# A change to a kernel

A Trainium2 kernel in raw Bass. Each change is traced through the code before it is run; then its result is given, and at the end why.

## The inputs

From the reference program:

~~~python
D_MODEL = 2048
BATCH = 1
SEQ = 256
DEPTH = 1
SB_HEADS = 4
SB_HEAD_DIM = 256
SB_WIDTH = SB_HEADS * SB_HEAD_DIM
Q_BLOCK = 128
K_BLOCK = 128
GM_GROUPS = 4
GM_CHUNK = 128
GM_WIDTH = 512
GM_GROUP_DIM = GM_WIDTH // GM_GROUPS
S5_WIDTH = 512
S5_GROUP_DIM = 16
S5_GROUPS = S5_WIDTH // S5_GROUP_DIM
S5_STATE = 64
S5_DT_MIN = 1e-3
S5_DT_MAX = 1e-1
N_BRANCH = 3
MEM_LEN = 256
X_HEADS = 4
X_HEAD_DIM = 128
X_WIDTH = X_HEADS * X_HEAD_DIM
FFN_HIDDEN = ((8 * D_MODEL + 3 * 256 - 1) // (3 * 256)) * 256
RMS_EPS = 1e-6
OFF_Q = SB_WIDTH
OFF_K = OFF_Q + SB_WIDTH
OFF_V = OFF_K + SB_WIDTH
OFF_GM = OFF_V + 2 * GM_WIDTH
OFF_S5 = OFF_GM + S5_WIDTH
N_IN = OFF_S5 + N_BRANCH * D_MODEL
kernel_name = "hybrid_sb_gmlp_s5_gated_block"
~~~

The reference program's inputs, by name, type and shape:

~~~text
x: float32 [1, 256, 2048]
mem: float32 [1, 256, 2048]
mix_pre_gain: float32 [1, 2048]
mix_post_gain: float32 [1, 2048]
w_in: float32 [1, 2048, 10752]
gm_v_gain: float32 [1, 512]
gm_w_s: float32 [1, 4, 128, 128]
gm_b_s: float32 [1, 4, 128]
s5_lam_re: float32 [1, 32, 64]
s5_lam_im: float32 [1, 32, 64]
s5_log_dt: float32 [1, 32]
s5_b_re: float32 [1, 32, 64, 16]
s5_b_im: float32 [1, 32, 64, 16]
s5_c_re: float32 [1, 32, 16, 64]
s5_c_im: float32 [1, 32, 16, 64]
s5_d: float32 [1, 512]
s5_w_glu: float32 [1, 512, 1024]
w_br_a: float32 [1, 1024, 2048]
w_br_b: float32 [1, 512, 2048]
w_br_c: float32 [1, 512, 2048]
w_out: float32 [1, 2048, 2048]
xattn_pre_gain: float32 [1, 2048]
xattn_post_gain: float32 [1, 2048]
mem_gain: float32 [1, 2048]
w_xq: float32 [1, 2048, 512]
w_xkv: float32 [1, 2048, 1024]
w_xo: float32 [1, 512, 2048]
ffn_pre_gain: float32 [1, 2048]
ffn_post_gain: float32 [1, 2048]
w_ffn_in: float32 [1, 2048, 11264]
w_ffn_out: float32 [1, 5632, 2048]
~~~

## The kernel

This version passes the check below. Parts that the changes do not touch are left out, as marked.

~~~python
from contextlib import ExitStack
import math
import concourse.bass as bass
from concourse import mybir
F32 = mybir.dt.float32
F32R = mybir.dt.float32r
ACT = mybir.ActivationFunctionType
ALU = mybir.AluOpType
AX = mybir.AxisListType
P = 128
HALVES = 2
SEQ = P * HALVES
D = 2048
NC = 512
KT = D // P
UK = 2
RING = 4
CU = KT // UK
HEADS, HDIM = 4, 256
GROUPS, GCHUNK = 4, 128
S5_PAIRS, S5_TILES = 16, 4
STATE, GCH = 64, 16
XHEADS, XDIM = 4, 128
FFN = 5632
OFF_GATES = 3072 + 1024 + 512
OFF_S5 = 3072 + 1024
EPS = 1e-6
U_S5, U_PRE, U_PROJ, U_MID, U_GLU, U_GATE = 0, 8, 24, 88, 104, 108
U_BR, U_OUT, U_MK, U_XQ, U_MV = 172, 204, 236, 244, 252
U_XO, U_FI, U_FO, U_END = 260, 268, 444, 532
G_S5, G_PRE, G_PROJ, G_MID, G_GLU, G_GATE, G_BR, G_OUT, G_MK, G_XQ, G_MV, G_XO, G_FI, G_FO = (
    0, 1, 3, 11, 13, 15, 23, 35, 39, 40, 41, 42, 46, 68)
T_X, T_GLU, T_BR, T_MEM, T_X1, T_X2, T_FFN = 0, 8, 10, 18, 26, 34, 42
N_X, N_GM, N_Y1, N_MEM, N_X1, N_Y2, N_X2, N_Y3 = range(8)
C_MIX, C_XAT, C_MEM, C_FFN, C_LRE, C_LIM, C_LDT, C_D, C_BS, C_END = 0, 16, 32, 48, 64, 80, 96, 112, 116, 120
# ... lines 36 to 43 left out
        self.engine, self.sem, self.count, self.offset = engine, sem, 0, 0
# ... lines 45 to 54 left out
def trunk(nc, x, mem, mix_pre_gain, mix_post_gain, w_in, gm_v_gain, gm_w_s, gm_b_s,
# ... lines 56 to 58 left out
    with ExitStack() as ctx:
# ... lines 60 to 65 left out
        def sem(name):
            return ctx.enter_context(nc.semaphore(name))
# ... lines 68 to 70 left out
        xT_hi = at("xT_hi", 48, [KT, SEQ], F32R)
        xT_lo = at("xT_lo", 64, [KT, SEQ], F32R)
# ... lines 73 to 76 left out
        ycT_hi = at("ycT_hi", 96, [4, SEQ], F32R)
        ycT_lo = at("ycT_lo", 100, [4, SEQ], F32R)
        gT_hi = at("gT_hi", 112, [4, SEQ], F32R)
        gT_lo = at("gT_lo", 116, [4, SEQ], F32R)
# ... lines 81 to 83 left out
        yc = at("yc", 128, [HALVES, NC])
        gates = at("gates", 132, [12, HALVES, NC])
# ... lines 86 to 96 left out
        rows = at("rows", 192, [P])
# ... lines 98 to 109 left out
        sig_g = at("sig_g", 132, [HALVES, NC])
# ... lines 111 to 124 left out
        xres = at("xres", 180, [HALVES, D])
        mg = at("mg", 196, [HALVES, NC])
        mt = at("mt", 200, [NC])
        mT_hi = at("mT_hi", 80, [KT, SEQ], F32R)
        mT_lo = at("mT_lo", 96, [KT, SEQ], F32R)
        mq = at("mq", 112, [HALVES, NC])
        yg = at("yg", 116, [HALVES, D])
        post_gain = at("post_gain", 132, [D])
        k_tok = at("k_tok", 140, [HALVES, XHEADS, XDIM])
        v_tok = at("v_tok", 144, [HALVES, XHEADS, XDIM])
        q_tok = at("q_tok", 148, [HALVES, XHEADS, XDIM])
        kxT = at("kxT", 152, [XHEADS, SEQ])
        qxT = at("qxT", 156, [XHEADS, SEQ])
        prob = at("prob", 160, [XHEADS, HALVES, SEQ])
        pT = at("pT", 168, [XHEADS, 2, SEQ])
        oT_hi = at("oT_hi", 176, [XHEADS, SEQ], F32R)
        oT_lo = at("oT_lo", 196, [XHEADS, SEQ], F32R)
        xsm = at("xsm", 200, [4, XHEADS * HALVES])
        hT_hi = at("hT_hi", 80, [FFN // P, SEQ], F32R)
        hT_lo = at("hT_lo", 124, [FFN // P, SEQ], F32R)
        silu_g = at("silu_g", 168, [HALVES, NC])
        hb = at("hb", 172, [HALVES, NC])
        yg3 = at("yg3", 48, [HALVES, D])
        post_gain3 = at("post_gain3", 64, [D])
        junk = at("junk", 202.5, [NC])
        ident = at("ident", 204.5, [P])
# ... lines 151 to 157 left out
        rstd = at("rstd", 207.6875, [8, HALVES])
        halfpi = at("halfpi", 207.75, [1])
        scrap = at("scrap", 207.78125, [4])
        acc = ps("acc", [P, HALVES, NC])
# ... lines 162 to 168 stand in the diff
        acc_taken = [sem("acc0_taken"), sem("acc1_taken")]
        turned, turn_hi, turn_lo = sem("turned"), sem("turn_hi"), sem("turn_lo")
        inv_ready, rstd_ready = sem("inv_ready"), sem("rstd_ready")
        act_own, dve_own, pool_own = sem("act_own"), sem("dve_own"), sem("pool_own")
        x_landed = [sem(f"x_landed{i}") for i in range(4)]
        gain_row_landed, rows_landed, ldt_spread = sem("gain_row_landed"), sem("rows_landed"), sem("ldt_spread")
# ... lines 175 to 181 left out
        s5_x, s5_y, s5_ysb, s5_gelu, gT_hi_ready, gT_ready = (
# ... lines 183 to 190 left out
        ws_landed, ws_turned, wsT_ready, mixed_done, yb_ready, yb_turned, yb_hi, yb_lo = (
            sem("ws_landed"), sem("ws_turned"), sem("wsT_ready"), sem("mixed_done"), sem("yb_ready"),
            sem("yb_turned"), sem("yb_hi"), sem("yb_lo"))
        mg_ready, xres_landed, gain_landed, mq_landed, mq_squared = (
            sem("mg_ready"), sem("xres_landed"), sem("gain_landed"), sem("mq_landed"), sem("mq_squared"))
        squared, x1_ready, x2_ready = sem("squared"), sem("x1_ready"), sem("x2_ready")
        k_turned, kx_ready, q_turned, qx_ready = sem("k_turned"), sem("kx_ready"), sem("q_turned"), sem("qx_ready")
# ... lines 198 to 205 stand in the diff
        w_in_k, w_glu_k, wa_k, wb_k, wc_k = (kview(w[0]) for w in (w_in, s5_w_glu, w_br_a, w_br_b, w_br_c))
        w_out_k, w_xq_k, w_xkv_k, w_xo_k = (kview(w[0]) for w in (w_out, w_xq, w_xkv, w_xo))
        w_fi_k, w_fo_k = kview(w_ffn_in[0]), kview(w_ffn_out[0])
# ... lines 209 to 212 left out
        def _(sp_):
# ... lines 214 to 217 left out
            def load_chunk(u, j0, w, col, units, k0=0):
                for j in range(units):
                    load(u + j0 + j, (j0 + j) % RING,
                         w[:, k0 + UK * j:k0 + UK * (j + 1), bass.ds(col, NC)])
            def load_x(n):
                sp_.dma_start(x_tok[:, :, n * NC:(n + 1) * NC], x_v[:, :, n * NC:(n + 1) * NC]).then_inc(x_landed[n], 16)
            load_x(0)
            load_chunk(U_S5, 0, w_in_k, OFF_S5, 1)
            load_x(1)
            load_chunk(U_S5, 1, w_in_k, OFF_S5, 1, UK)
# ... lines 228 to 234 stand in the diff
                for c in range(2):
                    load_chunk(i * 16 + U_PROJ, CU * c, w_in_k, i * (2 * NC) + c * NC, CU)
            for c in range(2):
# ... lines 238 to 254 left out
            with sp_.Fori(0, 11) as i:
                load_chunk(i * 16 + U_FI, 0, w_fi_k, i * NC, CU)
                load_chunk(i * 16 + U_FI, CU, w_fi_k, i * NC + FFN, CU)
            with sp_.Fori(0, 2) as i:
# ... lines 259 to 265 stand in the diff
        def _(pool):
            own = Chain(pool, pool_own)
# ... lines 268 to 295 left out
            for k in range(7):
                L = 1 << k
# ... lines 298 to 346 left out
            g.dma_start(post_gain[:], mix_post_gain[0:1].to_broadcast([P, D])).then_inc(gain_landed, 16)
# ... lines 348 to 350 left out
            for h in range(HALVES):
                pool.wait_ge(acc_taken[h], G_OUT + 4)
# ... lines 353 to 358 stand in the diff
            a_ = nc.scalar
            def r_of(n, h):
                return rstd[:, n, h:h + 1]
            def split(ub, qb, j):
# ... lines 363 to 365 left out
                act.wait_ge(w_landed[j % RING], (qb + j // RING + 1) * 16)
                if not isinstance(u, int) or u >= RING:
                    act.wait_ge(unit_used, u - (RING - 1))
                a_.activation(w_hi[:, j % RING], raw[:, j % RING], ACT.Copy).then_inc(hi_ready, 1)
            def wait_acc(h, g, u_last):
                if h == 0:
# ... lines 372 to 381 stand in the diff
                    a_.activation(d, src, func, scale=r_of(norm, h) if norm is not None else 1.0).then_inc(acc_taken[h], 1)
            def square(g, u_last, n, col, before, b=0):
                for h in range(HALVES):
                    wait_acc(h, g, u_last)
                    a_.activation(junk[:], bank(b, h), ACT.Square,
                                  accum_out=ss[:, n % 4, h, bass.ds(col, 1)]).then_inc(squared, 1)
# ... lines 388 to 393 left out
            def turn_hi_parts(t, dst, k0, gain=None):
                for b in range(2):
                    act.wait_ge(turned, t + b + 1)
                    if gain is None:
                        last = a_.activation(dst[:, bass.ds(k0 + 2 * b, 2)].rearrange("p k t -> p (k t)"), tr[:, b], ACT.Copy)
                    else:
                        for k in range(2):
                            last = a_.activation(dst[:, bass.ds(k0 + (2 * b + k), 1)].rearrange("p k t -> p (k t)"),
                                                 tr[:, b, k * SEQ:(k + 1) * SEQ], ACT.Copy,
                                                 scale=cols[:, bass.ds(k0 + (gain + 2 * b + k), 1)])
                    last.then_inc(turn_hi, 1)
            def root(n, k):
                act.wait_ge(inv_ready, k + 1)
                a_.activation(rstd[:, n], inv[:, n], ACT.Sqrt).then_inc(rstd_ready, 1)
# ... lines 408 to 421 stand in the diff
            a_.activation(cols[:, 0:KT], side[:, 0, 0:KT], ACT.Copy).then_inc(cols_ready, 1)
            act.wait_ge(cols_ready, 1)
            turn_hi_parts(T_X, xT_hi, 0, C_MIX)
# ... lines 425 to 429 left out
            for j in range(CU):
# ... lines 431 to 442 left out
                if j == 5:
# ... lines 444 to 447 left out
                    a_.activation(sinA[:], ang[:], ACT.Sin).then_inc(prm_sin, 1)
                if j == 6:
                    root(N_X, 0)
                if j == 7:
                    act.wait_ge(rstd_ready, 1)
# ... lines 453 to 467 stand in the diff
                    if j == 0:
                        act.wait_ge(s5_turned, i + 1)
                        a_.activation(uB[:].rearrange("p a b -> p (a b)"), side[:, 0], ACT.Copy).then_inc(s5_uB, 1)
# ... lines 471 to 480 left out
            def gelu_step(j):
# ... lines 482 to 490 left out
                if j == 3:
                    root(N_GM, 1)
            gate_chunks(U_MID, U_MID // RING, G_MID, 10, 2, gelu_step)
            for j in range(4):
# ... lines 495 to 501 stand in the diff
                own.enter(i, 0, 2)
                def head_step(j):
                    if j == 1:
                        act.wait_ge(qk_turned, i + 1)
                        a_.activation(qT[:].rearrange("p a b -> p (a b)"), side[:, 0], ACT.Copy).then_inc(qT_ready, 1)
# ... lines 507 to 513 left out
                    if j == 10:
                        act.wait_ge(yb_turned, i + 1)
                        a_.activation(ybT_hi[:, bass.ds(i, 1)].rearrange("p k t -> p (k t)"), side[:, 1, SEQ:], ACT.Copy).then_inc(yb_hi, 1)
                    if j == 9:
                        act.wait_ge(lw_ready, i + 1)
                        a_.activation(wz[:], zm[:], ACT.Exp).then_inc(w_exp, 1)
                    if j == 13:
                        act.wait_ge(ya_done, i + 1)
# ... lines 522 to 533 stand in the diff
                branches(i, True)
            preload(1, ACT.Sqrt)
# ... lines 536 to 559 left out
            for j in range(CU):
                if j < 4:
                    square_quarter(N_X1, j, 10 + 2 * j)
                if j == 2:
                    act.wait_ge(k_turned, 1)
                    a_.activation(kxT[:, 0:2].rearrange("p a b -> p (a b)"), side[:, 0], ACT.Copy).then_inc(kx_ready, 1)
                if j == 5:
# ... lines 567 to 573 stand in the diff
                    for h in range(HALVES):
                        c = hd * HALVES + h
                        last = a_.activation(prob[:, hd, h], side[:, hd, h * SEQ:(h + 1) * SEQ], ACT.Exp,
# ... lines 577 to 597 stand in the diff
                split(U_MV, U_MV // RING, j + RING)
# ... lines 599 to 608 stand in the diff
                    if first and j in (0, 2):
                        turn_hi_parts(T_X2 + 4 + j, xT_hi, 8 + 2 * j, C_FFN)
                    if first and 1 <= j < 5:
# ... lines 612 to 616 left out
                    if j == 7:
                        if first:
                            act.wait_ge(rstd_ready, 7)
                        for h in range(HALVES):
                            wait_acc(h, i * 2 + G_FI, ub + j)
                            a_.activation(silu_g[:, h], acc[:, h], ACT.Silu, scale=r_of(N_X2, h)).then_inc(acc_taken[h], 1)
                    split(ub, qb, j + RING)
# ... lines 624 to 637 stand in the diff
            v_ = nc.vector
            def split(ub, j):
                u = ub + j
# ... lines 641 to 650 left out
            def turn_lo_parts(t, dst_hi, dst_lo, k0, gain=None, k0_gain=None):
                for b in range(2):
                    dve.wait_ge(turn_hi, t + b + 1)
                    if gain is None:
                        ks = bass.ds(k0 + 2 * b, 2)
                        last = v_.tensor_tensor(dst_lo[:, ks].rearrange("p k t -> p (k t)"), tr[:, b],
                                                dst_hi[:, ks].rearrange("p k t -> p (k t)").bitcast(F32), ALU.subtract)
                    else:
                        for k in range(2):
                            ks = bass.ds(k0 + (2 * b + k), 1)
                            last = v_.scalar_tensor_tensor(
                                dst_lo[:, ks].rearrange("p k t -> p (k t)"), tr[:, b, k * SEQ:(k + 1) * SEQ],
                                cols[:, bass.ds(k0 + (gain + 2 * b + k), 1)],
                                dst_hi[:, ks].rearrange("p k t -> p (k t)").bitcast(F32), ALU.mult, ALU.subtract)
                    last.then_inc(turn_lo, 1)
            def inverse(n, width, squares):
                if squares:
                    dve.wait_ge(squared, squares)
                parts = 1 if n == N_GM else 4
# ... lines 670 to 682 stand in the diff
                last.then_inc(ready, 1)
            turn_lo_parts(T_X, xT_hi, xT_lo, 0, C_MIX)
# ... lines 685 to 687 left out
            dve.wait_ge(rows_landed, 16 * 8)
# ... lines 689 to 849 left out
            with dve.Fori(0, 4) as i:
                own.enter(i, 0, 2)
                ub = i * 16 + U_GATE
                for j in range(16):
# ... lines 854 to 883 left out
                    if j == 14:
                        dve.wait_ge(ya_hi, i + 1)
                        k2 = bass.ds(i * 2, 2)
                        v_.tensor_tensor(yaT_lo[:, k2].rearrange("p k t -> p (k t)"), side[:, 2],
# ... lines 888 to 899 stand in the diff
                            wait_acc(h, i * 3 + (G_BR + br), ub + j)
                            if br == 0 and h == 0:
                                dve.wait_ge(acc_taken[1], G_BR)
                            gate = gates[:, bass.ds(i + 4 * br, 1), h].rearrange("p o n -> p (o n)")
                            if br == 0:
                                v_.tensor_tensor(mg[:, h], bank(br, h), gate, ALU.mult).then_inc(acc_taken[h], 1)
                            else:
                                v_.tensor_tensor(mt[:], bank(br, h), gate, ALU.mult).then_inc(acc_taken[h], 1)
                                dve.wait_ge(acc_taken[h], i * 3 + (G_BR + br + 1))
                                last = v_.tensor_tensor(mg[:, h], mg[:, h], mt[:], ALU.add)
# ... lines 910 to 920 left out
            for n in range(4):
                for j in range(CU):
                    if n == 0 and j == 2:
                        turn_lo_parts(T_BR + 6, xT_hi, xT_lo, 12)
                    if j == 4:
# ... lines 926 to 940 stand in the diff
                    dve.wait_ge(mq_squared, 4)
                    inverse(N_MEM, D, 0)
                split(U_MK, j + RING)
            for j in range(CU):
# ... lines 945 to 947 left out
                if j == 4:
                    inverse(N_X1, D, 18)
# ... lines 950 to 973 stand in the diff
                                         oT_hi[:, 2 * b:2 * b + 2].rearrange("p a b -> p (a b)").bitcast(F32), ALU.subtract).then_inc(xo_lo, 1)
                split(U_MV, j + RING)
            for j in range(8):
# ... lines 977 to 995 stand in the diff
                        inverse(N_X2, D, 34)
                    if not first and j == 3:
                        turn_lo_parts(i * 2 + (T_FFN - 2), hT_hi, hT_lo, i * 4 - 4)
                    if j == 15:
                        if first:
                            dve.wait_ge(rstd_ready, 7)
                        for h in range(HALVES):
                            wait_acc(h, i * 2 + (G_FI + 1), ub + j)
                            dve.wait_ge(acc_taken[h], i * 2 + (G_FI + 1))
                            last = v_.scalar_tensor_tensor(hb[:, h], bank(1, h), rstd[:, N_X2, h:h + 1], silu_g[:, h],
                                                           ALU.mult, ALU.mult)
                            last.then_inc(acc_taken[h], 1)
                    split(ub, j + RING)
# ... lines 1009 to 1026 stand in the diff
                for j in range(units):
                    s = (j0 + j) % RING
                    pe.wait_ge(lo_ready, ub + (j0 + j + 1))
                    for h in range(HALVES):
                        if first and j == 0 and lag:
                            pe.wait_ge(acc_taken[h], g + (1 - lag))
                        tok = slice(h * P, (h + 1) * P)
                        for k in range(UK):
                            kt = k0 + UK * j + k
                            begin, end = first and j == 0 and k == 0, last and j == units - 1 and k == UK - 1
                            pe.matmul(bank(b, h), hi[:, kt, tok], w_hi[:, s, k], start=begin, stop=False)
                            pe.matmul(bank(b, h), hi[:, kt, tok], w_lo[:, s, k], start=False, stop=False)
                            mm = pe.matmul(bank(b, h), lo[:, kt, tok], w_hi[:, s, k], start=False, stop=end)
                        if h == 0 and last and j == units - 1:
                            mm.then_inc(acc0_full, 1)
                    mm.then_inc(unit_used, 1)
                    if side_step is not None:
                        side_step(j0 + j)
            def turn(t, src):
                for b in range(2):
                    if not isinstance(t, int) or t + b >= 2:
                        pe.wait_ge(turn_lo, t + (b - 1))
                    for k in range(2):
                        for h in range(HALVES):
                            c = (2 * b + k) * P
                            tt = pe.transpose(tr[:, b, k * SEQ + h * P:k * SEQ + (h + 1) * P], src[:, h, c:c + P], ident[:])
                    tt.then_inc(turned, 1)
# ... lines 1054 to 1070 left out
            s5_units(3, 1)
            x_turn(3)
            s5_units(4, 1)
# ... lines 1074 to 1080 stand in the diff
                        pe.wait_ge(s5_staged, i + 1)
                        for h in range(HALVES):
                            pe.transpose(side[:, 0, h * P:(h + 1) * P], u_st[:, h], ident[:])
                        for r in range(2):
                            pe.transpose(side[:, 0, SEQ + r * P:SEQ + (r + 1) * P], B_st[:, r].rearrange("p q c -> p (q c)"), ident[:])
                            tt = pe.transpose(tr[:, 0, r * P:(r + 1) * P], C_st[:, r], ident[:])
# ... lines 1087 to 1095 left out
                    if j == 15:
                        pe.wait_ge(s5_x, i + 1)
                        for r, part in enumerate((m1, v_im)):
                            for q in range(4):
                                rws = slice(32 * q, 32 * q + 32)
                                mm = pe.matmul(tr[rws, 1, 0:SEQ], Cp[:, r, rws], part[:, q], start=(r == 0), stop=(r == 1))
                        mm.then_inc(s5_y, 1)
# ... lines 1103 to 1112 stand in the diff
                        pe.wait_ge(qkv_staged, i + 1)
                        for dst, src in ((0, q_st), (1, k_st)):
                            for dc in range(2):
                                for h in range(HALVES):
                                    tt = pe.transpose(side[:, dst, dc * SEQ + h * P:dc * SEQ + (h + 1) * P], src[:, dc, h], ident[:])
# ... lines 1118 to 1140 left out
                    if j == 9:
                        pe.wait_ge(yb_ready, i + 1)
                        for h in range(HALVES):
                            tt = pe.transpose(side[:, 1, SEQ + h * P:SEQ + (h + 1) * P], yb[:, h], ident[:])
                        tt.then_inc(yb_turned, 1)
                    if j == 12:
                        pe.wait_ge(wz_ready, i + 1)
                        for dc in range(2):
                            pe.matmul(side[:, 2, dc * SEQ:(dc + 1) * SEQ], v_st[:, dc, 0], wz[:, 0:SEQ], start=True, stop=False)
# ... lines 1150 to 1162 stand in the diff
                if not before:
                    pe.wait_ge(turn_lo, T_GLU + 2)
                chunk(ub, 6, i * 3 + (G_BR + 2), 2, ycT_hi, ycT_lo, b=2, lag=3)
# ... lines 1166 to 1188 left out
            def heads_turned(src, done):
                for b in range(2):
                    for hd in range(2 * b, 2 * b + 2):
                        for h in range(HALVES):
                            c = (hd % 2) * SEQ + h * P
                            tt = pe.transpose(side[:, b, c:c + P], src[:, h, hd], ident[:])
                    tt.then_inc(done, 1)
            pe.wait_ge(turn_lo, T_MEM + 8)
            chunk(U_MK, 0, G_MK, CU, mT_hi, mT_lo, x1_step, lag=2)
            def k_step(j):
                if j == 1:
# ... lines 1200 to 1207 stand in the diff
                        pe.wait_ge(acc_taken[h], G_XQ + 1)
                    pe.wait_ge(kx_ready, 2)
                    heads_turned(q_tok, q_turned)
                if j == 2:
                    pe.wait_ge(qx_ready, 2)
                    for hd in range(XHEADS):
# ... lines 1214 to 1227 stand in the diff
            for hd in range(XHEADS):
                for m in range(2):
# ... lines 1230 to 1238 stand in the diff
            x2_turn(0)
            x2_turn(1)
            for n in range(4):
                pe.wait_ge(turn_lo, T_X2 + 2 * n + 2)
# ... lines 1243 to 1245 left out
            def ffn_in(i, first):
                def step(j):
                    if j == 2:
                        for h in range(HALVES):
                            pe.wait_ge(acc_taken[h], i * 2 + G_FI)
                        turn(i * 2 + (T_FFN - 2), hb[:])
                if not first:
                    chunk(i * 16 + U_FI, 0, i * 2 + G_FI, CU, xT_hi, xT_lo, step, lag=2)
                chunk(i * 16 + U_FI, CU, i * 2 + (G_FI + 1), CU, xT_hi, xT_lo, b=1, lag=2)
# ... lines 1255 to 1267 stand in the diff
        "mem_gain", "w_xq", "w_xkv", "w_xo", "ffn_pre_gain", "ffn_post_gain", "w_ffn_in", "w_ffn_out"]
def kernel(**inputs):
    import numpy as _np
# ... lines 1271 to 1283 left out
~~~

## The check

Each version is built for the chip and then run in the instruction-level simulator with its race detector on. The run must end, and the outputs must be finite and agree with the reference within bounds. A version can fail by a data race, a semaphore race, a deadlock, NaN or inf, wrong values, a read of memory that it has not written, or a refusal by the build. The simulator fills memory that was never written with NaN and refuses most reads of bytes that still belong to an earlier tile.

## Change 1, to the kernel above

~~~diff
--- before.py
+++ after.py
@@ -162,7 +162,7 @@
         side = ps("side", [P, 4, NC])
         tr = ps("tr", [P, 2, NC])
         def bank(b, h):
-            return acc[:, h] if b == 0 else side[:, 2 * (b - 1) + h]
+            return acc[:, h] if b == 0 else tr[:, h] if b == 3 else side[:, 2 * (b - 1) + h]
         w_landed = [sem(f"w_landed{i}") for i in range(RING)]
         hi_ready, lo_ready, unit_used = sem("hi_ready"), sem("lo_ready"), sem("unit_used")
         acc0_full = sem("acc0_full")
@@ -198,8 +198,8 @@
         xz_done, xmax_ready, xexp_done, xp_ready, p_turned, pT_ready, xo_done, xo_hi, xo_lo = (
             sem("xz_done"), sem("xmax_ready"), sem("xexp_done"), sem("xp_ready"), sem("p_turned"),
             sem("pT_ready"), sem("xo_done"), sem("xo_hi"), sem("xo_lo"))
-        silu_ready, hb_ready, out_ready, out_landed = (
-            sem("silu_ready"), sem("hb_ready"), sem("out_ready"), sem("out_landed"))
+        silu_ready, hb_ready, y3_scaled, out_ready, out1_ready, out_landed = (
+            sem("silu_ready"), sem("hb_ready"), sem("y3_scaled"), sem("out_ready"), sem("out1_ready"), sem("out_landed"))
         block = ctx.enter_context(nc.Block())
         def kview(w):
             return w.rearrange("(k p) n -> p k n", p=P)
@@ -228,7 +228,16 @@
             load_x(2)
             load_chunk(U_S5, 2, w_in_k, OFF_S5, 1, 2 * UK)
             load_x(3)
-            load_chunk(U_S5, 3, w_in_k, OFF_S5, CU - 3, 3 * UK)
+            load_chunk(U_S5, 3, w_in_k, OFF_S5, 1, 3 * UK)
+            sp_.dma_start(junk[C_LDT:C_LDT + S5_PAIRS, 0:2], s5_log_dt[0].rearrange("(q e) -> q e", e=2)).then_inc(rows_landed, 16)
+            for r0, v in ((C_LRE, s5_lam_re), (C_LIM, s5_lam_im)):
+                sp_.dma_start(rows[r0:r0 + S5_PAIRS, :].rearrange("q (e n) -> q e n", e=2),
+                              v[0].rearrange("(q e) n -> q e n", e=2)).then_inc(rows_landed, 16)
+            for r0, v in ((C_XAT, xattn_pre_gain), (C_MEM, mem_gain), (C_FFN, ffn_pre_gain)):
+                sp_.dma_start(rows[r0:r0 + KT, :], v[0].rearrange("(k p) -> k p", p=P)).then_inc(rows_landed, 16)
+            sp_.dma_start(rows[C_D:C_D + 4, :], s5_d[0].rearrange("(k p) -> k p", p=P)).then_inc(rows_landed, 16)
+            sp_.dma_start(rows[C_BS:C_BS + 4, :], gm_b_s[0]).then_inc(rows_landed, 16)
+            load_chunk(U_S5, 4, w_in_k, OFF_S5, CU - 4, 4 * UK)
             for c in range(2):
                 load_chunk(U_PRE, CU * c, w_in_k, OFF_GATES + (8 + c) * NC, CU)
             with sp_.Fori(0, 4) as i:
@@ -259,7 +268,9 @@
                 for c in range(2):
                     load_chunk(i * 44 + U_FO, 22 * c, w_fo_k, i * (2 * NC) + c * NC, 22)
             for n in range(4):
-                sp_.wait_ge(out_ready, n + 1)
+                sp_.wait_ge(out_ready, n + 2)
+                if n:
+                    sp_.wait_ge(out1_ready, n)
                 sp_.dma_start(out_v[:, :, n * NC:(n + 1) * NC], xres[:, :, n * NC:(n + 1) * NC]).then_inc(out_landed, 16)
             sp_.wait_ge(out_landed, 64)
         @block.gpsimd
@@ -353,6 +364,10 @@
             g.dma_start(post_gain[:], xattn_post_gain[0:1].to_broadcast([P, D])).then_inc(gain_landed, 16)
             pool.wait_ge(unit_used, U_FO)
             g.dma_start(post_gain3[:], ffn_post_gain[0:1].to_broadcast([P, D])).then_inc(gain_landed, 16)
+            for n in range(1, 4):
+                pool.wait_ge(y3_scaled, n)
+                q = slice(n * NC, (n + 1) * NC)
+                g.tensor_tensor(xres[:, 1, q], xres[:, 1, q], yg3[:, 1, q], ALU.add).then_inc(out1_ready, 1)
         @block.scalar
         def _(act):
             own = Chain(act, act_own)
@@ -372,10 +387,10 @@
                     act.wait_ge(acc0_full, g + 1)
                 else:
                     act.wait_ge(unit_used, u_last + 1)
-            def take(g, u_last, dst, func, norm=None):
+            def take(g, u_last, dst, func, norm=None, b=0):
                 for h in range(HALVES):
                     wait_acc(h, g, u_last)
-                    src = acc[:, h]
+                    src = bank(b, h)
                     d = dst(h)
                     if len(d.shape) == 3:
                         src = src.rearrange("p (b c) -> p b c", c=P)
@@ -408,14 +423,6 @@
             def preload(k, func):
                 a_.activation(scrap[:, k:k + 1], halfpi[:], func)
             act.dma_start(rows[C_MIX:C_MIX + KT, :], mix_pre_gain[0].rearrange("(k p) -> k p", p=P)).then_inc(gain_row_landed, 16)
-            act.dma_start(junk[C_LDT:C_LDT + S5_PAIRS, 0:2], s5_log_dt[0].rearrange("(q e) -> q e", e=2)).then_inc(rows_landed, 16)
-            for r0, v in ((C_LRE, s5_lam_re), (C_LIM, s5_lam_im)):
-                act.dma_start(rows[r0:r0 + S5_PAIRS, :].rearrange("q (e n) -> q e n", e=2),
-                              v[0].rearrange("(q e) n -> q e n", e=2)).then_inc(rows_landed, 16)
-            for r0, v in ((C_XAT, xattn_pre_gain), (C_MEM, mem_gain), (C_FFN, ffn_pre_gain)):
-                act.dma_start(rows[r0:r0 + KT, :], v[0].rearrange("(k p) -> k p", p=P)).then_inc(rows_landed, 16)
-            act.dma_start(rows[C_D:C_D + 4, :], s5_d[0].rearrange("(k p) -> k p", p=P)).then_inc(rows_landed, 16)
-            act.dma_start(rows[C_BS:C_BS + 4, :], gm_b_s[0]).then_inc(rows_landed, 16)
             act.wait_ge(const_ready, 1)
             preload(0, ACT.Exp)
             act.wait_ge(cols_turned, 1)
@@ -453,15 +460,15 @@
                     take(G_S5, U_S5 + j, lambda h: s5u[:, :, h, :], ACT.Copy, N_X)
                 split(U_S5, 0, j + RING)
             act.dma_start(vgain[:], gm_v_gain[0:1].to_broadcast([P, NC])).then_inc(vgain_landed, 16)
-            def gate_chunks(ub, qb, g, slot, n, step):
+            def gate_chunks(ub, qb, g, slot, n, step, accs=(0, 3)):
                 for j in range(CU * n):
                     step(j)
                     if j % CU == CU - 1:
                         c = j // CU
                         take(g + c, ub + j,
-                             lambda h: gates[:, bass.ds(slot + c, 1), h, :].rearrange("p o n -> p (o n)"), ACT.Sigmoid, N_X)
+                             lambda h: gates[:, bass.ds(slot + c, 1), h, :].rearrange("p o n -> p (o n)"), ACT.Sigmoid, N_X, accs[c])
                     split(ub, qb, j + RING)
-            gate_chunks(U_PRE, U_PRE // RING, G_PRE, 8, 2, lambda j: None)
+            gate_chunks(U_PRE, U_PRE // RING, G_PRE, 8, 2, lambda j: None, (3, 0))
             with act.Fori(0, 4) as i:
                 ub, qb = i * 16 + U_PROJ, i * 4 + U_PROJ // RING
                 for j in range(16):
@@ -495,7 +502,7 @@
                 if j == 1:
                     take(G_GLU, U_GLU + j, lambda h: yc[:, h], ACT.Copy)
                 if j == 3:
-                    take(G_GLU + 1, U_GLU + j, lambda h: sig_g[:, h], ACT.Sigmoid)
+                    take(G_GLU + 1, U_GLU + j, lambda h: sig_g[:, h], ACT.Sigmoid, None, 3)
                 split(U_GLU, U_GLU // RING, j + RING)
             act.wait_ge(yc_ready, 1)
             with act.Fori(0, 4) as i:
@@ -522,12 +529,14 @@
                         a_.activation(yaT_hi[:, bass.ds(i * 2, 2)].rearrange("p k t -> p (k t)"), side[:, 2], ACT.Copy).then_inc(ya_hi, 1)
                 gate_chunks(i * 16 + U_GATE, i * 4 + U_GATE // RING, i * 2 + G_GATE, i * 2, 2, head_step)
                 own.leave(4)
-            turn_hi_parts(T_GLU, ycT_hi, 0)
             def branches(i, before):
                 ub, qb = i * 8 + U_BR, i * 2 + U_BR // RING
                 for j in range(8):
-                    if j == 1 and before:
-                        turn_hi_parts(i * 2 + (T_BR - 2), xT_hi, i * 4 - 4)
+                    if j == 1:
+                        if before:
+                            turn_hi_parts(i * 2 + (T_BR - 2), xT_hi, i * 4 - 4)
+                        else:
+                            turn_hi_parts(T_GLU, ycT_hi, 0)
                     split(ub, qb, j + RING)
             branches(0, False)
             with act.Fori(1, 4) as i:
@@ -567,7 +576,7 @@
                     root(N_X1, 4)
                 if j == 7:
                     act.wait_ge(rstd_ready, 5)
-                    take(G_XQ, U_XQ + j, lambda h: q_tok[:, h].rearrange("p a b -> p (a b)"), ACT.Copy, N_X1)
+                    take(G_XQ, U_XQ + j, lambda h: q_tok[:, h].rearrange("p a b -> p (a b)"), ACT.Copy, N_X1, 2)
                 split(U_XQ, U_XQ // RING, j + RING)
             def exps(heads):
                 for hd in heads:
@@ -577,21 +586,22 @@
                                              scale=XDIM ** -0.5, bias=xsm[:, 1, c:c + 1], accum_out=xsm[:, 2, c:c + 1])
                     last.then_inc(xexp_done, 1)
             for j in range(CU):
-                if j == 1:
+                if j == 0:
                     act.wait_ge(q_turned, 1)
                     a_.activation(qxT[:, 0:2].rearrange("p a b -> p (a b)"), side[:, 0], ACT.Copy).then_inc(qx_ready, 1)
-                if j == 4:
+                if j == 3:
                     act.wait_ge(xmax_ready, 1)
                     exps((0, 1))
+                if j == 4:
+                    exps((2, 3))
                 if j == 5:
-                    exps((2, 3))
+                    preload(2, ACT.Sqrt)
                 if j == 6:
-                    preload(2, ACT.Sqrt)
-                if j == 7:
-                    take(G_MV, U_MV + j, lambda h: v_tok[:, h].rearrange("p a b -> p (a b)"), ACT.Copy, N_MEM)
                     for hd in range(2):
                         act.wait_ge(p_turned, hd + 1)
                         a_.activation(pT[:, hd].rearrange("p a b -> p (a b)"), side[:, hd], ACT.Copy).then_inc(pT_ready, 1)
+                if j == 7:
+                    take(G_MV, U_MV + j, lambda h: v_tok[:, h].rearrange("p a b -> p (a b)"), ACT.Copy, N_MEM)
                     for b in range(2):
                         act.wait_ge(xo_done, b + 1)
                         a_.activation(oT_hi[:, 2 * b:2 * b + 2].rearrange("p a b -> p (a b)"), tr[:, b], ACT.Copy).then_inc(xo_hi, 1)
@@ -599,10 +609,11 @@
             for j in range(8):
                 if j % 2:
                     square(G_XO + j // 2, U_XO + j, N_Y2, j // 2, 18 + j - 1, j // 2 % 3)
+                if j == 7:
+                    root(N_Y2, 5)
+                    turn_hi_parts(T_X2, xT_hi, 0, C_FFN)
                 split(U_XO, U_XO // RING, j + RING)
-            root(N_Y2, 5)
-            for n in range(2):
-                turn_hi_parts(T_X2 + 2 * n, xT_hi, 4 * n, C_FFN)
+            turn_hi_parts(T_X2 + 2, xT_hi, 4, C_FFN)
             def ffn_in(i, first):
                 ub, qb = i * 16 + U_FI, i * 4 + U_FI // RING
                 for j in range(16):
@@ -624,14 +635,20 @@
             ffn_in(0, True)
             with act.Fori(1, 11) as i:
                 ffn_in(i, False)
-            turn_hi_parts(T_FFN + 20, hT_hi, 40)
             preload(3, ACT.Sqrt)
             for n in range(4):
                 for j in range(22 * n, 22 * n + 22):
+                    if j == 2:
+                        turn_hi_parts(T_FFN + 20, hT_hi, 40)
                     if j == 22 * n + 21:
                         square(G_FO + n, U_FO + j, N_Y3, n, 34 + 2 * n, n % 2)
                     split(U_FO, U_FO // RING, j + RING)
             root(N_Y3, 7)
+            act.wait_ge(rstd_ready, 8)
+            for n in range(1, 4):
+                act.wait_ge(acc_taken[1], G_FO + (n + 1))
+                q = slice(n * NC, (n + 1) * NC)
+                a_.activation(yg3[:, 1, q], yg3[:, 1, q], ACT.Copy, scale=r_of(N_Y3, 1)).then_inc(y3_scaled, 1)
         @block.vector
         def _(dve):
             own = Chain(dve, dve_own)
@@ -670,13 +687,17 @@
                 own.link(v_.tensor_reduce(inv[:, n], ss[:, n % 4, :, 0:parts], AX.X, ALU.add))
                 own.link(v_.tensor_scalar(inv[:, n], inv[:, n], 1.0 / width, EPS, ALU.mult, ALU.add))
                 v_.reciprocal(inv[:, n], inv[:, n]).then_inc(inv_ready, 1)
-            def gained(sq, dst, gain, col, b=0):
+            def gained(sq, dst, gain, col, b=0, norm=None):
                 for h in range(HALVES):
                     dve.wait_ge(squared, sq + h)
+                    if norm is not None and h == 1:
+                        inverse(norm, D, 0)
                     v_.tensor_tensor(dst[:, h, bass.ds(col, NC)], bank(b, h), gain[:, bass.ds(col, NC)],
                                      ALU.mult).then_inc(acc_taken[h], 1)
-            def residual(n, src, norm, ready):
+            def residual(n, src, norm, ready, g_end):
                 for h in range(HALVES):
+                    if n == 3:
+                        dve.wait_ge(acc_taken[h], g_end)
                     q = slice(n * NC, (n + 1) * NC)
                     last = v_.scalar_tensor_tensor(xres[:, h, q], src[:, h, q], rstd[:, norm, h:h + 1],
                                                    xres[:, h, q], ALU.mult, ALU.add)
@@ -888,12 +909,14 @@
                                          yaT_hi[:, k2].rearrange("p k t -> p (k t)").bitcast(F32), ALU.subtract).then_inc(ya_lo, 1)
                     split(ub, j + RING)
                 own.leave(4)
-            turn_lo_parts(T_GLU, ycT_hi, ycT_lo, 0)
             def branches(i, before):
                 ub = i * 8 + U_BR
                 for j in range(8):
-                    if j == 1 and before:
-                        turn_lo_parts(i * 2 + (T_BR - 2), xT_hi, xT_lo, i * 4 - 4)
+                    if j == 1:
+                        if before:
+                            turn_lo_parts(i * 2 + (T_BR - 2), xT_hi, xT_lo, i * 4 - 4)
+                        else:
+                            turn_lo_parts(T_GLU, ycT_hi, ycT_lo, 0)
                     if j in (3, 5, 7):
                         br = (j - 3) // 2
                         for h in range(HALVES):
@@ -926,15 +949,14 @@
                         turn_lo_parts(T_MEM + 2 * n, mT_hi, mT_lo, 4 * n, C_MEM)
                     if j == 7:
                         dve.wait_ge(gain_landed, 16)
-                        gained(2 * n + 3, yg, post_gain, n * NC, n % 2)
+                        gained(2 * n + 3, yg, post_gain, n * NC, n % 2, N_Y1 if n == 3 else None)
                     split(U_OUT, CU * n + j + RING)
-            inverse(N_Y1, D, 10)
             for j in range(CU):
                 if j == 0:
                     dve.wait_ge(rstd_ready, 3)
                     dve.wait_ge(xres_landed, 16)
                 if 1 <= j < 5:
-                    residual(j - 1, yg, N_Y1, x1_ready)
+                    residual(j - 1, yg, N_Y1, x1_ready, G_MK)
                 if 3 <= j < 7:
                     turn_lo_parts(T_X1 + 2 * (j - 3), xT_hi, xT_lo, 4 * (j - 3), C_XAT)
                 if j == 5:
@@ -950,24 +972,25 @@
                 split(U_XQ, j + RING)
             MX, NB, SUM, INV = range(4)
             for j in range(CU):
-                if j == 1:
+                if j == 0:
                     dve.wait_ge(q_turned, 2)
                     v_.tensor_copy(qxT[:, 2:4].rearrange("p a b -> p (a b)"), side[:, 1]).then_inc(qx_ready, 1)
-                if j == 3:
+                if j == 2:
                     dve.wait_ge(xz_done, 1)
                     own.link(v_.tensor_reduce(xsm[:, MX], side[:].rearrange("p a (h m) -> p (a h) m", h=2), AX.X, ALU.max))
                     v_.tensor_scalar(xsm[:, NB], xsm[:, MX], -(XDIM ** -0.5), None, ALU.mult).then_inc(xmax_ready, 1)
-                if j in (5, 6):
-                    for hd in (0, 1) if j == 5 else (2, 3):
+                if j in (4, 5):
+                    for hd in (0, 1) if j == 4 else (2, 3):
                         dve.wait_ge(xexp_done, hd + 1)
                         own.link(v_.reciprocal(xsm[:, INV, 2 * hd:2 * hd + 2], xsm[:, SUM, 2 * hd:2 * hd + 2]))
                         for h in range(HALVES):
                             last = v_.tensor_scalar(prob[:, hd, h], prob[:, hd, h], xsm[:, INV, 2 * hd + h:2 * hd + h + 1], None, ALU.mult)
                         last.then_inc(xp_ready, 1)
-                if j == 7:
+                if j == 6:
                     for hd in range(2, 4):
                         dve.wait_ge(p_turned, hd + 1)
                         v_.tensor_copy(pT[:, hd].rearrange("p a b -> p (a b)"), side[:, hd]).then_inc(pT_ready, 1)
+                if j == 7:
                     for b in range(2):
                         dve.wait_ge(xo_hi, b + 1)
                         v_.tensor_tensor(oT_lo[:, 2 * b:2 * b + 2].rearrange("p a b -> p (a b)"), tr[:, b],
@@ -977,19 +1000,20 @@
                 if j % 2:
                     if j == 1:
                         dve.wait_ge(gain_landed, 32)
-                    gained(19 + 2 * (j // 2), yg, post_gain, (j // 2) * NC, j // 2 % 3)
+                    gained(19 + 2 * (j // 2), yg, post_gain, (j // 2) * NC, j // 2 % 3, N_Y2 if j == 7 else None)
+                if j == 7:
+                    dve.wait_ge(rstd_ready, 6)
+                    residual(0, yg, N_Y2, x2_ready, G_XO + 4)
+                    residual(1, yg, N_Y2, x2_ready, G_XO + 4)
+                    turn_lo_parts(T_X2, xT_hi, xT_lo, 0, C_FFN)
                 split(U_XO, j + RING)
-            inverse(N_Y2, D, 26)
-            dve.wait_ge(rstd_ready, 6)
-            residual(0, yg, N_Y2, x2_ready)
-            for n in range(2):
-                residual(n + 1, yg, N_Y2, x2_ready)
-                turn_lo_parts(T_X2 + 2 * n, xT_hi, xT_lo, 4 * n, C_FFN)
+            residual(2, yg, N_Y2, x2_ready, G_XO + 4)
+            turn_lo_parts(T_X2 + 2, xT_hi, xT_lo, 4, C_FFN)
             def ffn_in(i, first):
                 ub = i * 16 + U_FI
                 for j in range(16):
                     if first and j == 0:
-                        residual(3, yg, N_Y2, x2_ready)
+                        residual(3, yg, N_Y2, x2_ready, G_XO + 4)
                     if first and j in (0, 2):
                         turn_lo_parts(T_X2 + 4 + j, xT_hi, xT_lo, 8 + 2 * j, C_FFN)
                     if first and j == 5:
@@ -1009,18 +1033,23 @@
             ffn_in(0, True)
             with dve.Fori(1, 11) as i:
                 ffn_in(i, False)
-            turn_lo_parts(T_FFN + 20, hT_hi, hT_lo, 40)
             for n in range(4):
                 for j in range(22 * n, 22 * n + 22):
+                    if j == 2:
+                        turn_lo_parts(T_FFN + 20, hT_hi, hT_lo, 40)
                     if j == 22 * n + 21:
                         if n == 0:
                             dve.wait_ge(gain_landed, 48)
-                        gained(35 + 2 * n, yg3, post_gain3, n * NC, n % 2)
+                        gained(35 + 2 * n, yg3, post_gain3, n * NC, n % 2, N_Y3 if n == 3 else None)
                     split(U_FO, j + RING)
-            inverse(N_Y3, D, 42)
             dve.wait_ge(rstd_ready, 8)
             for n in range(4):
-                residual(n, yg3, N_Y3, out_ready)
+                for h in range(HALVES if n == 0 else 1):
+                    if n == 3:
+                        dve.wait_ge(acc_taken[h], G_FO + 4)
+                    q = slice(n * NC, (n + 1) * NC)
+                    v_.scalar_tensor_tensor(xres[:, h, q], yg3[:, h, q], rstd[:, N_Y3, h:h + 1],
+                                            xres[:, h, q], ALU.mult, ALU.add).then_inc(out_ready, 1)
         @block.tensor
         def _(pe):
             def chunk(ub, j0, g, units, hi, lo, side_step=None, first=True, last=True, k0=0, b=0, lag=1):
@@ -1074,7 +1103,7 @@
             s5_units(5, 1)
             s5_units(6, 2)
             for c in range(2):
-                chunk(U_PRE, CU * c, G_PRE + c, CU, xT_hi, xT_lo)
+                chunk(U_PRE, CU * c, G_PRE + c, CU, xT_hi, xT_lo, b=3 - 3 * c, lag=2 * c)
             with pe.Fori(0, 4) as i:
                 def s5_step(j):
                     if j == 0:
@@ -1103,10 +1132,11 @@
                 for c in range(2):
                     chunk(i * 16 + U_PROJ, CU * c, i * 2 + (G_PROJ + c), CU, xT_hi, xT_lo, s5_step)
             for c in range(2):
-                chunk(U_MID, CU * c, G_MID + c, CU, xT_hi, xT_lo)
-            pe.wait_ge(gT_ready, 4)
+                if c == 1:
+                    pe.wait_ge(gT_ready, 4)
+                chunk(U_MID, CU * c, G_MID + c, CU, xT_hi, xT_lo, b=3 * c, lag=1 + c)
             for c in range(2):
-                chunk(U_GLU, 2 * c, G_GLU + c, 2, gT_hi, gT_lo)
+                chunk(U_GLU, 2 * c, G_GLU + c, 2, gT_hi, gT_lo, b=3 * c, lag=2)
             with pe.Fori(0, 4) as i:
                 def head_step(j):
                     if j == 0:
@@ -1150,13 +1180,16 @@
                             mm = pe.matmul(side[:, 2, dc * SEQ + P:(dc + 1) * SEQ], v_st[:, dc, 1], wz[:, SEQ:], start=False, stop=True)
                         mm.then_inc(ya_done, 1)
                 for c in range(2):
-                    chunk(i * 16 + U_GATE, CU * c, i * 2 + (G_GATE + c), CU, xT_hi, xT_lo, head_step)
-            turn(T_GLU, yc[:])
+                    chunk(i * 16 + U_GATE, CU * c, i * 2 + (G_GATE + c), CU, xT_hi, xT_lo, head_step, b=3 * c, lag=2)
             def branches(i, before):
                 def step(j):
                     if j == 1 and before:
                         pe.wait_ge(mg_ready, i)
                         turn(i * 2 + (T_BR - 2), mg[:])
+                    if j == 1 and not before:
+                        for h in range(HALVES):
+                            pe.wait_ge(acc_taken[h], G_BR)
+                        turn(T_GLU, yc[:])
                 ub = i * 8 + U_BR
                 chunk(ub, 0, i * 3 + G_BR, 4, yaT_hi, yaT_lo, step, lag=3 if before else 1)
                 chunk(ub, 4, i * 3 + (G_BR + 1), 2, ybT_hi, ybT_lo, b=1, lag=3)
@@ -1200,8 +1233,9 @@
                     for h in range(HALVES):
                         pe.wait_ge(acc_taken[h], G_MK + 1)
                     heads_turned(k_tok, k_turned)
-            pe.wait_ge(turn_lo, T_X1 + 8)
-            chunk(U_XQ, 0, G_XQ, CU, xT_hi, xT_lo, k_step)
+            for n in range(4):
+                pe.wait_ge(turn_lo, T_X1 + 2 * n + 2)
+                chunk(U_XQ, 2 * n, G_XQ, 2, xT_hi, xT_lo, k_step, first=(n == 0), last=(n == 3), k0=4 * n, b=2, lag=2)
             def soft_step(j):
                 if j == 0:
                     for h in range(HALVES):
@@ -1214,14 +1248,15 @@
                         for h in range(HALVES):
                             mm = pe.matmul(side[:, hd, h * SEQ:(h + 1) * SEQ], qxT[:, hd, h * P:(h + 1) * P], kxT[:, hd], start=True, stop=True)
                     mm.then_inc(xz_done, 1)
-            chunk(U_MV, 0, G_MV, CU, mT_hi, mT_lo, soft_step)
-            for hd in range(XHEADS):
-                pe.wait_ge(xp_ready, hd + 1)
-                for m in range(2):
-                    for h in range(HALVES):
-                        c = m * SEQ + h * P
-                        tt = pe.transpose(side[:, hd, c:c + P], prob[:, hd, h, m * P:(m + 1) * P], ident[:])
-                tt.then_inc(p_turned, 1)
+                if j == 6:
+                    for hd in range(XHEADS):
+                        pe.wait_ge(xp_ready, hd + 1)
+                        for m in range(2):
+                            for h in range(HALVES):
+                                c = m * SEQ + h * P
+                                tt = pe.transpose(side[:, hd, c:c + P], prob[:, hd, h, m * P:(m + 1) * P], ident[:])
+                        tt.then_inc(p_turned, 1)
+            chunk(U_MV, 0, G_MV, CU, mT_hi, mT_lo, soft_step, lag=2)
             for h in range(HALVES):
                 pe.wait_ge(acc_taken[h], G_MV + 1)
             pe.wait_ge(pT_ready, 4)
@@ -1230,9 +1265,11 @@
                     mm = pe.matmul(tr[:, hd // 2, (hd % 2) * SEQ:(hd % 2 + 1) * SEQ], v_tok[:, m, hd], pT[:, hd, m], start=(m == 0), stop=(m == 1))
                 if hd % 2:
                     mm.then_inc(xo_done, 1)
-            pe.wait_ge(xo_lo, 2)
-            for c in range(4):
-                chunk(U_XO, 2 * c, G_XO + c, 2, oT_hi, oT_lo, b=c % 3, lag=1 if c == 0 else 3)
+            for k in range(2):
+                pe.wait_ge(xo_lo, k + 1)
+                chunk(U_XO, k, G_XO, 1, oT_hi, oT_lo, first=(k == 0), last=(k == 1), k0=UK * k)
+            for c in range(1, 4):
+                chunk(U_XO, 2 * c, G_XO + c, 2, oT_hi, oT_lo, b=c % 3, lag=3)
             def x2_turn(n):
                 pe.wait_ge(x2_ready, n + 1)
                 turn(T_X2 + 2 * n, xres[:, :, n * NC:(n + 1) * NC])
@@ -1255,13 +1292,17 @@
             ffn_in(0, True)
             with pe.Fori(1, 11) as i:
                 ffn_in(i, False)
-            for h in range(HALVES):
-                pe.wait_ge(acc_taken[h], G_FO)
-            turn(T_FFN + 20, hb[:])
-            pe.wait_ge(turn_lo, T_FFN + 22)
-            with pe.Fori(0, 2) as i:
-                for c in range(2):
-                    chunk(i * 44 + U_FO, 22 * c, i * 2 + (G_FO + c), 22, hT_hi, hT_lo, b=c, lag=2)
+            def last_step(j):
+                if j == 1:
+                    for h in range(HALVES):
+                        pe.wait_ge(acc_taken[h], G_FO)
+                    turn(T_FFN + 20, hb[:])
+            pe.wait_ge(turn_lo, T_FFN + 20)
+            for n in range(4):
+                chunk(U_FO, 22 * n, G_FO + n, 20, hT_hi, hT_lo, last_step, last=False, b=n % 2, lag=2)
+                if n == 0:
+                    pe.wait_ge(turn_lo, T_FFN + 22)
+                chunk(U_FO, 22 * n + 20, G_FO + n, 2, hT_hi, hT_lo, first=False, k0=20 * UK, b=n % 2)
 _INS = ["x", "mem", "mix_pre_gain", "mix_post_gain", "w_in", "gm_v_gain", "gm_w_s", "gm_b_s",
         "s5_lam_re", "s5_lam_im", "s5_log_dt", "s5_b_re", "s5_b_im", "s5_c_re", "s5_c_im", "s5_d",
         "s5_w_glu", "w_br_a", "w_br_b", "w_br_c", "w_out", "xattn_pre_gain", "xattn_post_gain",
~~~

### Trace

1. Hunks in order.
 - `bank(3,h)` becomes `tr[:, h]`; semaphores `y3_scaled` and `out1_ready` are added.
 - Eight small loads into `rows`/`junk` move from the ACT queue to SP, after unit 3.
 - The final store waits on `out_ready` n+2 and `out1_ready` n. Pool adds the h=1 half of the last residual for n=1..3, and ACT scales it in `yg3`.
 - `take` gets `b`. PRE, MID, GLU and GATE groups alternate between `acc` and `tr`. The T_GLU turn moves into `branches(0)`.
 - XQ goes to bank 2, split over four turns. The softmax steps shift one unit earlier, and the p transposes move inside MV.
 - `inverse` moves inside `gained`. `residual` gets `g_end`. X2 turns begin inside XO j=7, and XO starts by halves.
 - The last FFN turn moves under FO unit 1, and FO is unrolled on PE.

2. Small loads. The count is 1+2+3+1+1 = 8, and DVE waits `rows_landed` 16*8 = 128. Could SP block before issuing them? They follow units 0 to 3, which fill the four slots for the first time; unit 4, the first reuse, comes after them. The guard of `junk` against ACT's squares lies in omitted lines. Issue on the ACT queue was never completion, so the move takes away no completion wait.

3. PRE. Group 1 goes to `tr` with lag 0, so it has no wait. The earlier tenants of `tr` are the X turns, and S5 units 6 and 7 consume their last tiles before this chunk; the wait on `turn_lo` there is in omitted lines. Group 2 goes to bank 0 with lag 2 and waits `acc_taken` ≥ 1, which is S5's take. ACT uses `accs=(3, 0)` and PE uses `b=3 - 3 * c`: 3, then 0. Group 3 waits ≥ 3, so `tr` is read out before `s5_step(0)` transposes into `tr[:, 0]`.

4. MID. Group 11 is bank 0 and waits 11; group 12 is `tr` and waits 11 plus `gT_ready` 4. Can `gT_ready` 4 arrive with only eight MID units used? At that point `unit_used` = 96. ACT's `split` at step j needs 88+j+1, so ACT and DVE can reach step 8. The gelu part of `gelu_step` is omitted, and only its `j == 3` tail shows. PE has no MID side step, so nothing printed makes that work depend on PE chunk 1. An open risk stays in the omitted lines.

5. GLU and GATE. Group 13 (bank 0) waits 12, group 14 (`tr`) waits 13, group 15 waits 14, group 16 waits 15, and at i=3 groups 21 and 22 wait 20 and 21. Each wait names the take of the previous tenant. ACT's takes use bank 3 for odd c, and GLU's second take passes 3. The printed `head_step` code uses `side` 0, 1 and 2 only; lines 1118-1140 are omitted. `sig_g` aliases gate slot 0, and ACT still waits `yc_ready` first.

6. T_GLU turn. After BR unit 1, PE waits `acc_taken` ≥ 23 for both halves, so group 22 has left `tr`; `turn` then waits `turn_lo` 7 and 8. ACT and DVE take it at j=1, with units up to 4 already split. Branch c waits `turn_lo` 10. No cycle.

7. Inverse inside `gained`. For N_Y1, h=1 waits `squared` 9+1 = 10; for N_Y2, 26; for N_Y3, 42, the old counts. The linked chain then covers every earlier `yg` write except n=3, h=1. The Trainium skill says the DRAIN does not make a DVE read after its own write safe; a semaphore does. `residual(3)` waits `acc_taken[h]` ≥ 39 or 46, exactly after groups 38 and 45. Could another engine's take meet that wait? The X2 case closes on print: FI's first group needs T_X2+8, hence `x2_ready` 4. For X1 the turns run under MK through `x1_step` (omitted), and DVE's `turn_lo_parts` at MK j=3..6 agrees with that. The first x1 turn already follows `residual(0)`, which is issued after `gained`.

8. XQ. Bank 2 is `side` 2 and 3; the k turns use `side` 0 and 1. Units 2n with k0=4n give kt 4n..4n+3, matching turn n. Start is only at n=0 and stop at n=3. ACT takes with b=2. MV has lag 2 and waits 40, MK's take of bank 0. `soft_step(0)` waits 41 before q turns, and z at j=2 overwrites `side` 2 and 3 only after that.

9. Softmax. PE at `soft_step(6)` has `unit_used` 259. ACT's splits through j=6 need at most 259. `xmax_ready` comes at DVE j=2, exps at ACT j=3 and 4, and `xp_ready` reaches 4 at DVE j=5, all reachable. `p_turned` is consumed at j=6. Transposes into `side[:, hd]` follow `xp_ready` hd+1, hence that head's exp and the max. `pT_ready` 4 precedes XO on `side`.

10. XO and X2. The halves wait `xo_lo` 1 and 2, kt 0-1 and 2-3, with start on the first only. Groups 43, 44 and 45 wait 41, 42 and 43. At j=7 ACT waits for turn 34, which needs only `x2_ready` 1 from DVE j=7; all eight XO units were split at j=3. PE then does x2_turn(1) after `turn_lo` 35 and 36. No cycle.

11. FO. `turn_lo` 62 covers hT tiles 0..39, and 20 units read exactly 40 tiles. After unit 1 PE waits `acc_taken` 68, so `hb` is written, and turns 62 and 63 give `turn_lo` 64 before tiles 40..43. Group 68 waits 67 (silu's bank 0 take), 69 waits 68, 70 waits 69, 71 waits 70. `acc0_full` rises once per group, in the second piece.

12. Output. DVE raises `out_ready` to 2, 3, 4, 5; SP waits 2, 3, 4, 5. ACT waits `acc_taken[1]` 70, 71, 72 for n=1..3, then scales `yg3` h=1. Pool waits `y3_scaled` n and adds, all in SBUF, where Pool is legal. DVE writes only h=0 for those columns, and its n=3 read waits 72. SP waits `out1_ready` n, and `out_ready`, `out1_ready` and `y3_scaled` each have one incrementing engine. The arithmetic is y·rstd + x as before.

13. The riskiest new access is group 12 in `tr` during MID, closed by `pe.wait_ge(gT_ready, 4)`. What stays open is a hang there, or a `tr` use in the omitted head steps, and no printed line shows either. The forecast is a pass.

Verdict before the run: it passes the check (chance of passing: 83 in 100).

### Result

The version passed the check.

## Why change 1 passed

A near version failed with a data race:

~~~text
RaceCondition: Single-core race (core 0)
READ(yg3_128) without proper synchronization with prior op WRITE(yg3_128) which is DVE instruction #1047, but this READ is only synchronized with DVE instructions through #1046.
Prior Instruction I-4502 : DVE TensorTensor out=[dt.float32@yg3_128_set+3584:[[4096, 128], [1, 512]]] in=[dt.float32@side_set+512:[[2048, 128], [1, 512]], dt.float32@post_gain3_129_set+1536:[[2048, 128], [1, 512]]] op=AluOpType.mult  update:S[acc1_taken]++1
[cut]
~~~

From that version to this one (the hunks that bear on the fault; 6 others are left out):

~~~diff
--- before.py
+++ after.py
@@ -639,4 +645,9 @@
                     split(U_FO, U_FO // RING, j + RING)
             root(N_Y3, 7)
+            act.wait_ge(rstd_ready, 8)
+            for n in range(1, 4):
+                act.wait_ge(acc_taken[1], G_FO + (n + 1))
+                q = slice(n * NC, (n + 1) * NC)
+                a_.activation(yg3[:, 1, q], yg3[:, 1, q], ACT.Copy, scale=r_of(N_Y3, 1)).then_inc(y3_scaled, 1)
         @block.vector
         def _(dve):
@@ -684,6 +695,8 @@
                     v_.tensor_tensor(dst[:, h, bass.ds(col, NC)], bank(b, h), gain[:, bass.ds(col, NC)],
                                      ALU.mult).then_inc(acc_taken[h], 1)
-            def residual(n, src, norm, ready):
+            def residual(n, src, norm, ready, g_end):
                 for h in range(HALVES):
+                    if n == 3:
+                        dve.wait_ge(acc_taken[h], g_end)
                     q = slice(n * NC, (n + 1) * NC)
                     last = v_.scalar_tensor_tensor(xres[:, h, q], src[:, h, q], rstd[:, norm, h:h + 1],
@@ -1032,5 +1045,10 @@
             dve.wait_ge(rstd_ready, 8)
             for n in range(4):
-                residual(n, yg3, N_Y3, out_ready)
+                for h in range(HALVES if n == 0 else 1):
+                    if n == 3:
+                        dve.wait_ge(acc_taken[h], G_FO + 4)
+                    q = slice(n * NC, (n + 1) * NC)
+                    v_.scalar_tensor_tensor(xres[:, h, q], yg3[:, h, q], rstd[:, N_Y3, h:h + 1],
+                                            xres[:, h, q], ALU.mult, ALU.add).then_inc(out_ready, 1)
         @block.tensor
         def _(pe):
~~~

The place most likely to break is the last quarter of `yg3` for h=1. `gained` now runs `inverse` before that half is written. The chain through `inv_ready`, ACT's `root` and `rstd_ready` 8 therefore covers earlier DVE writes but not this one. In the old order `inverse` followed every `gained`, so `rstd_ready` covered it.

The near run shows the gap. Its prior op writes `yg3_128_set+3584`, which is 2048+1536, so h=1, n=3. It raises `acc1_taken`. The read is synchronized only through DVE #1046, likely the reciprocal just before write #1047. The message does not name the reader; likely it is the near version's `residual(n, yg3, N_Y3, out_ready)` at n=3, h=1.

In this version DVE no longer reads that half. ACT does, after `act.wait_ge(acc_taken[1], G_FO + (n + 1))`, which is 72 at n=3, the count only that write completes. DVE's own n=3 read of h=0 waits `acc_taken[0]` at `G_FO + 4`, also 72.

The deciding rule comes from the Trainium skill's Vector engine page and agrees with the message: DVE program order and its DRAIN do not make a same-engine read after write safe; a semaphore does.

On a chip. No chip run of this version is shown, and a pass in the simulator leaves that open.

The trace in hindsight. The forecast was right. Steps 7 and 12 decided it: step 7 found that the inverse chain covers all but the n=3, h=1 write and cited the semaphore rule, and step 12 found the waits of 72. Recounted, `G_FO + 4` is 72, and `out_ready` rises to 2, 3, 4, 5 against SP's waits 2, 3, 4, 5.

Step 13 ranked `gT_ready` in MID as riskiest, while the near run broke at `yg3`. The pass settles for the simulator the open doubts that rested on left-out lines: the `junk` guard in step 2, the gelu part in step 4, the `tr` use by omitted head steps in step 5, and `x1_step` in step 7.

To carry over. When a reduction is moved ahead of the last write of a buffer, check whether the later readers relied on that reduction's semaphore chain to cover the write. Each such reader, on the same engine too, then needs a wait that covers that last write, such as one on the count it raises, or, on the same engine, an explicit drain.
